# A change to a kernel

A Trainium2 kernel in raw Bass. Each change is traced through the code before it is run; then its result is given, and at the end why.

## The inputs

From the reference program:

~~~python
D_MODEL = 1024
BATCH = 1
SEQ = 512
DEPTH = 1
HEAD_DIM = 64
N_SB_HEADS = 8
N_FOX_HEADS = 8
SB_WIDTH = N_SB_HEADS * HEAD_DIM
FOX_WIDTH = N_FOX_HEADS * HEAD_DIM
MIX_WIDTH = SB_WIDTH + FOX_WIDTH
IN_WIDTH = 3 * SB_WIDTH + 3 * FOX_WIDTH + N_FOX_HEADS
D_FF = 2816
BLOCK_Q = 128
N_MOD = 9
EPS = 1e-6
CHUNK = 64
N_META = 16
Q_BLOCK = 128
GLA_HEADS = 4
GLA_DK = 64
GLA_DV = 128
GLA_GATE_RANK = 16
GLA_TAU = 16.0
GLA_QK = GLA_HEADS * GLA_DK
GLA_VW = GLA_HEADS * GLA_DV
MLA_HEADS = 4
MLA_Q_RANK = 256
MLA_KV_RANK = 128
MLA_NOPE = 128
MLA_ROPE = 64
MLA_V = 128
MLA_OUT = MLA_HEADS * MLA_V
ROPE_BASE = 10000.0
D_MIX = GLA_VW + MLA_OUT
IN_WIDTHS = (GLA_QK, GLA_QK, GLA_VW, GLA_VW, GLA_GATE_RANK, MLA_Q_RANK, MLA_KV_RANK, MLA_ROPE)
D_IN = sum(IN_WIDTHS)
N_GROUPS = 8
EXPERTS_PER_GROUP = 8
N_EXPERTS = N_GROUPS * EXPERTS_PER_GROUP
TOP_K = 2
D_EXPERT = 512
MOE_BLOCK = 128
_drawn_inputs = setup_inputs
def setup_inputs(seed=0):
    out = dict(first_inputs(seed))
    for name, value in second_inputs(seed + 1).items():
        if name != "x":
            out[name + "_2"] = value
    return out
def setup_inputs(seed=0):
    import zlib
    import numpy as np
    out = dict(_drawn_inputs(seed))
    spreads = {}
    factors = {'g_ffn1': 4.005,
     'g_mix': 2.908,
     'g_q': 6.484,
     'g_k': 7.056,
     'g_ffn2': 4.01,
     'mix_norm_2': 3.181,
     'gla_b_a_2': 2.67,
     'gla_out_norm_2': 4.666,
     'mla_q_norm_2': 8.0,
     'mla_kv_norm_2': 8.0,
     'ffn_norm_2': 2.772,
     'router_group_b_2': 6.252,
     'router_expert_b_2': 21.369,
     'final_norm_2': 7.98}
    for name, (base, spread) in spreads.items():
        noise = np.random.default_rng([zlib.crc32(name.encode()), seed]).standard_normal(out[name].shape)
        drawn = base * np.exp(spread * noise) if base else spread * noise
        out[name] = jnp.asarray(drawn.astype(out[name].dtype))
    for name, factor in factors.items():
        out[name] = (out[name] * factor).astype(out[name].dtype)
    return out
~~~

## The kernel

This version passes the check below. Parts that the changes do not touch are left out, as marked.

~~~python
from contextlib import ExitStack
import numpy as np
import concourse.bass as bass
from concourse import mybir
ALU = mybir.AluOpType
ACT = mybir.ActivationFunctionType
F32 = mybir.dt.float32
I32 = mybir.dt.int32
U32 = mybir.dt.uint32
AX_X = mybir.AxisListType.X
P = 128
D = 1024
KC = D // P
# ... lines 14 to 20 left out
N_SLOT = 6
SLOT = 4096
# ... lines 23 to 46 left out
NG, NE = 8, 64
DE = 512
CAP = 32
QUAD = 4
# ... lines 51 to 53 left out
NT = SEQ // P
# ... lines 55 to 94 left out
        self.filled = [0] * N_SLOT
        self.freed = [1] * N_SLOT
    def take(self, s, dmas, times=1):
        before = (self.filled[s], self.freed[s])
# ... lines 99 to 101 left out
def build(nc, a, out):
    ctx = ExitStack()
    with ctx:
        def sb(name, shape, dt=F32):
            return ctx.enter_context(nc.sbuf_tensor(name, shape, dt))
        def sem(name):
            return ctx.enter_context(nc.semaphore(name))
        slots = sb("slots", [P, N_SLOT * SLOT])
        ring = [slots[:, SLOT * s:SLOT * (s + 1)] for s in range(N_SLOT)]
        extra = sb("extra", [P, SLOT])
# ... lines 112 to 122 left out
        ps = ctx.enter_context(nc.psum_tensor("ps", [P, 8, 512], F32))
        def const(name):
            at, n = CONST[name]
            return cst[:, at:at + n]
# ... lines 127 to 129 left out
        ident, ones = const("ident"), const("ones")
# ... lines 131 to 165 left out
        filled = [sem(f"filled{s}") for s in range(N_SLOT)]
# ... lines 167 to 248 left out
        qr = ring[0][:, 2048:3072].rearrange("p (h t) -> p h t", h=GH // 2)
        kn = [gk[:, 0], gk[:, 1], aL, part(9296, TOK)]
        mv = ring[3][:, 0:2560].rearrange("p (t n) -> p t n", t=5)
        PB = [tmp[:, j, :] for j in range(2)]
        mPT = big[:, 0:640].rearrange("p (b q) -> p b q", b=5)
        glst = sb("glst", [P, 64])
        w_a2 = ring[1][0:16, 2304:2560]
        w_qb = ring[1][:, 2560:4096].rearrange("p (k n) -> p k n", k=2)
        w_kvb = ring[2][:, 0:1024]
        h2 = part(0, 4096).rearrange("p (t d) -> p t d", t=NT)
        u2 = part(4096, 4096).rearrange("p (t d) -> p t d", t=NT)
        turned = [part(9216 + D * j, D).rearrange("p (k t) -> p k t", k=KC) for j in range(2)]
        picked_rows = [part(10240 + 256 * j, 256) for j in range(2)]
        gain_row = part(8192, D)
        wr = ring[3][:, 2560:2560 + KC * 72].rearrange("p (k n) -> p k n", k=KC)
        bias_row = ring[3][:, 3200:3272]
# ... lines 265 to 268 left out
        mo = xT[:, :, :].rearrange("p k t -> p (k t)")
        xsT = mo[:, 0:1024].rearrange("p (k s) -> p k s", k=KC)
        ys = mo[:, 1024:2048]
        mo2 = hT[:, :, :].rearrange("p k t -> p (k t)")
        sg = [part(9216 + 512 * j, 512)[0:CAP] for j in range(2)]
        hrow = [mo2[0:CAP, 2432 + 512 * j:2944 + 512 * j] for j in range(2)]
        hid = [mo2[:, 3456 + P * j:3456 + P * (j + 1)].rearrange("p (c s) -> p c s", c=4) for j in range(2)]
        gate_rows = mo2[:, 3712:4224].rearrange("p (t m) -> p t m", t=NT)
        picked = [mo[:, 2048 + 512 * k:2560 + 512 * k].rearrange("p (t s) -> p t s", t=NT) for k in range(2)]
        quad_hot = mo[:, 3072:3584].rearrange("p (t s) -> p t s", t=NT)
        gate_hot = mo[:, 3584:4096].rearrange("p (t s) -> p t s", t=NT)
        s_rn = sem("mean_square_ready")
# ... lines 281 to 283 left out
        def scratch(*shape):
            n = 1
            for m in shape:
                n *= m
            ap = rb[:, at[0]:at[0] + n]
            at[0] += n
            if len(shape) == 1:
                return ap
            names = "abcd"[:len(shape)]
            return ap.rearrange("p (" + " ".join(names) + ") -> p " + " ".join(names),
# ... lines 294 to 299 stand in the diff
        rx = scratch(NT * NG + NT)
        pick = scratch(NT, NG, 8)
        Mk = [scratch(NT, NE) for _ in range(2)]
        Mh = scratch(NT, NE)
        Mc = scratch(NT, NE)
        slot = scratch(NT, NE)
        cnt, nblk, blk_end = (scratch(NE) for _ in range(3))
        pos = scratch(NT, 2)
        n_quad = scratch(1)
        expert_col = scratch(1)
        quad_no = scratch(MAX_QUADS)
        assert at[0] <= 2432
        sq_row = part(9216 + 512, D)
        first_hot = part(10752, 512).rearrange("p (t j s) -> p t j s", t=NT, j=QUAD)
# ... lines 314 to 344 left out
        s_xr = sem("residual_turned")
        s_xrc = sem("residual_copied")
        s_h2 = sem("mixed_ready")
        s_un = sem("normed_row_ready")
# ... lines 349 to 351 left out
        s_lgc = sem("router_weights_and_logits_scaled")
        s_pkc = sem("first_rows_copied")
        s_rx = sem("router_exp")
        s_M = sem("router_onehot_ready")
        s_rk = sem("ranks_done")
        s_pos = sem("router_rows_ready")
        s_tb = sem("tables_done")
        s_be = sem("block_expert_ready")
        s_bet = sem("block_expert_turned")
        s_row = sem("gain_in")
        s_xt = sem("expert_in_picked")
        s_xtc = sem("expert_in_ready")
        s_mg = sem("expert_gate_done")
        s_mu = sem("expert_up_done")
        s_my = sem("expert_down_done")
        s_eg = sem("expert_sigmoid_ready")
        s_hd = sem("expert_hidden_ready")
        s_ha = sem("expert_hidden_rows_ready")
# ... lines 370 to 382 left out
        def w2(n):
            return ring[ITEM_SLOT[n]][:, 0:KC * ITEMS2[n][1]].rearrange("p (k n) -> p k n", k=KC)
        A_LOW = 16
        ROPE_AT = 3 * P
        UNITS = [(3, ROPE_AT, ROPE + A_LOW, True, kr[0:ROPE, :]), (3, 2 * P, P, True, kv),
# ... lines 388 to 390 left out
                 (1, 0, CAP, None, gv[0:META, 0]), (1, 0, P, None, gv[:, 1]), (1, 0, P, None, gv[:, 2]),
# ... lines 392 to 401 left out
        MLA_PARTS = [(p, kind, 2 * p + j) for p in range(GH // 2) for kind, j in ((0, 0), (1, 0), (2, 0), (0, 1), (2, 1))]
# ... lines 403 to 408 left out
        def unit_psum(n):
            b = unit_bank(n)
            _, _, m, wide, _ = UNITS[n]
# ... lines 412 to 416 left out
        MLA_UNITS = [(h, t) for h in range(GH) for t in (3, 0, 2, 1)]
        def mla_at(un):
            return 1024 * (un % 2) + (512 - META if MLA_UNITS[un][1] == NT - 1 else 0)
        def mla_z(un):
            _, t = MLA_UNITS[un]
# ... lines 422 to 434 left out
        N_ITEM = FC // 2
        N_DOWN = KC // 2
        HALF = SEQ // 2
        N_PROD = 7
# ... lines 439 to 463 left out
        SUMS = 4 * (N_ITEM + N_DOWN)
        TOKEN_SUMS = 9
# ... lines 466 to 483 left out
        accs = [acc, acc_2[:, :]]
        spent = cst[:, CONST["resets"][0]:CONST["resets"][0] + 5 * DE].rearrange("p (k n) -> p k n", k=5)
        EARLY = 3
        early_gate = [spent[:, k, :] for k in range(5)] + [tmp[:, b, 0:DE] for b in range(2)] + [acc_2[:, :]]
# ... lines 488 to 493 stand in the diff
            return (q[0], q[1] - 1)
        def behind(q):
            return (q[0], q[1] + 1)
        block = ctx.enter_context(nc.Block())
        @block.sync
        def _(sp):
            u = Uses()
            sp.dma_start(cst[:, 0:n_first], a["const"][:, 0:n_first]).then_inc(s_in, 16)
            xin = ring[5][:, :].rearrange("p (t d) -> p t d", t=4)
# ... lines 503 to 506 left out
            sp.dma_start(ring[4][0:META, 0:D], a["meta_tokens_2"]).then_inc(s_meta, 16)
# ... lines 508 to 511 left out
            def mod_item(m):
                sp.dma_start(ring[2][:, :].rearrange("p (k n) -> p k n", k=KC),
                             w_mod[:, :, (MOD_FIRST + m) * 512:(MOD_FIRST + m + 1) * 512]).then_inc(s_mw, 16)
            for s in range(MOD_FIRST):
                sp.wait_ge(freed[s], u.take(s, 1)[1])
                sp.dma_start(ring[s][:, :].rearrange("p (k n) -> p k n", k=2), w_mod[:, 2 * s:2 * s + 2, 0:MOD_FIRST * 512])\
                    .then_inc(filled[s], 16)
            def ffn(r):
# ... lines 520 to 522 left out
                def gate_up(n):
                    for g, w in enumerate((wg, wu)):
                        sp.dma_start(gu_view(n % 2)[:, g], w[:, :, n * 256:(n + 1) * 256]).then_inc(s_gw[n % 2], 16)
                def down(d):
                    sp.dma_start(down_view(d), wd[:, :, d * 256:(d + 1) * 256]).then_inc(s_dw[d % 2], 16)
                for n in range(2):
                    sp.wait_ge(freed[n], u.take(n, 0, 0)[1])
                    gate_up(n)
# ... lines 531 to 546 left out
                if r == 0:
                    sp.dma_start(cst[:, n_first:], a["const"][:, n_first:]).then_inc(s_late, 16)
# ... lines 549 to 556 left out
            def pair_weights(p):
# ... lines 558 to 561 left out
                for w in range(3):
                    sp.dma_start(view[:, :, w], w_in[:, :, at + w * 512:at + w * 512 + P]).then_inc(filled[s], 16)
# ... lines 564 to 568 left out
            for n, s in enumerate((4, 5)):
                sp.wait_ge(freed[s], u.take(s, 1)[1])
                sp.dma_start(ring[s][:, :].rearrange("p (f n) -> p f n", f=4), w_o[:, 4 * n:4 * n + 4, :])\
                    .then_inc(filled[s], 16)
            u.take(0, 0)
            ffn(1)
            for n in (3, 0, 2, 1):
# ... lines 576 to 580 left out
                if n == 3:
                    sp.dma_start(w2(n)[:, :, ROPE_AT + ROPE:], w_in2[:, :, c0:c0 + A_LOW]).then_inc(filled[slot_n], 16)
                    sp.dma_start(w2(n)[:, :, 0:ROPE_AT + ROPE], w_in2[:, :, c0 + A_LOW:c0 + w]).then_inc(filled[slot_n], 16)
                else:
                    sp.dma_start(w2(n), w_in2[:, :, c0:c0 + w]).then_inc(filled[slot_n], 16)
                if n == 3:
                    sp.wait_ge(freed[1], u.take(1, 5)[1])
                    sp.dma_start(w_a2, a["gla_w_a2_2"][0]).then_inc(filled[1], 16)
                    for k in range(2):
                        rows = a["mla_w_qb_2"][0][k * P:(k + 1) * P, :].rearrange("p (h n) -> p h n", h=GH)
                        sp.dma_start(w_qb[:, k, 0:GH * P].rearrange("p (h n) -> p h n", h=GH), rows[:, :, 0:P]).then_inc(filled[1], 16)
                        sp.dma_start(w_qb[:, k, GH * P:].rearrange("p (h n) -> p h n", h=GH), rows[:, :, P:]).then_inc(filled[1], 16)
            sp.wait_ge(freed[2], u.take(2, 1)[1])
            sp.dma_start(w_kvb, a["mla_w_kvb_2"][0]).then_inc(filled[2], 16)
# ... lines 595 to 597 left out
            sp.dma_start(bias_row, a["router_bias"].to_broadcast([P, NG + NE])).then_inc(s_late, 16)
            for n, s in enumerate((4, 5)):
                sp.wait_ge(freed[s], u.take(s, 1)[1])
                sp.dma_start(ring[s][:, :].rearrange("p (f n) -> p f n", f=4), w_out2[:, 4 * n:4 * n + 4, :])\
                    .then_inc(filled[s], 16)
            experts = [[a[f"expert_w_{n}_2"][0].rearrange("e (p k) n -> e p (k n)", p=P) for n in ("gate", "up")],
                       a["expert_w_down_2"][0].rearrange("e (p f) n -> e p (f n)", p=P)]
            def gate_or_up(j, n, e):
                sp.dma_start(ring[3 * j + n][:, :], experts[0][n][bass.ds(e, 1)].rearrange("e p n -> (e p) n"))\
                    .then_inc(filled[3 * j + n], 16)
            def down_rows(j, e):
                sp.dma_start(ring[3 * j + 2][:, :], experts[1][bass.ds(e, 1)].rearrange("e p n -> (e p) n"))\
                    .then_inc(filled[3 * j + 2], 16)
            u.take(0, 0)
# ... lines 612 to 620 stand in the diff
            sp.dma_start(spent, early[0][:, 0:5]).then_inc(s_early, 16)
            sp.dma_start(tmp[:, :, 0:DE], early[0][:, 5:7]).then_inc(s_early, 16)
            sp.dma_start(acc_2[:, :], early[0][:, 7]).then_inc(s_early, 16)
            sp.dma_start(eb[:, :, :], early[1][:, 0:2]).then_inc(s_early, 16)
# ... lines 625 to 644 stand in the diff
            n_pairs = sp.value_load(pairs_ix[0:1, 0:1], min_val=NE // 2, max_val=2 * MAX_QUADS)
            def gate_up_in(j, block):
                e = sp.value_load(expert_ix[0:1, bass.ds(block, 1)], min_val=0, max_val=NE - 1)
                for n, done in enumerate((s_mg, s_mu)):
                    sp.wait_ge(done, block + 1)
                    gate_or_up(j, n, e)
            def down_in(j, block):
                e = sp.value_load(expert_ix[0:1, bass.ds(block, 1)], min_val=0, max_val=NE - 1)
                sp.wait_ge(s_my, block + 1)
                down_rows(j, e)
            sp.dma_start(gain_row, a["final_norm_2"].to_broadcast([P, D])).then_inc(s_row, 16)
# ... lines 656 to 663 left out
            for t in range(NT):
                sp.wait_ge(s_fin, t + 1)
                sp.dma_start(out[0, t * P:(t + 1) * P, :], h2[:, t, :]).then_inc(s_out, 16)
            sp.wait_ge(s_out, 16 * NT)
        @block.tensor
        def _(pe):
# ... lines 670 to 674 left out
            xin = ring[5][:, :].rearrange("p (t d) -> p t d", t=4)
# ... lines 676 to 682 left out
            for k in range(KC):
                last = nc.tensor.transpose(ps[:, 1, k * META:(k + 1) * META], ring[4][0:META, k * P:(k + 1) * P],
# ... lines 685 to 689 left out
            def first_norm_sum(n):
                pe.wait_ge(s_sq, n + 1)
                mm(ps[:, 0, :], ones, tmp[:, n % 2, META:TOK], start=(n == 0), stop=(n == KC - 1)).then_inc(s_ss, 1)
            def norm_sum(r):
# ... lines 694 to 697 left out
                for b, (t0, w) in enumerate(HALVES[r]):
                    mm(ps[:, b, 0:w], ones, tmp[:, 1, t0:t0 + w], start=False, stop=True).then_inc(s_ss, 1)
# ... lines 700 to 702 left out
            for s in range(MOD_FIRST):
                pe.wait_ge(filled[s], u.take(s, 1)[0] + 16)
# ... lines 705 to 724 left out
            def gate_up(r, n):
                w = gu_view(n % 2)
                x_bank, y_bank, z_bank = block_banks(n + 1)
                low, high = w[:, :, 0:4, :], w[:, :, 4:8, :]
                def product(bank, lhs, rhs, first=False):
                    for g in range(2):
                        for k in range(4):
                            if n == 0 and first and g == 0 and bank is not y_bank:
                                pe.wait_ge(s_hn, normed_count(2 * r, 0, k + (0 if bank is x_bank else 4)))
                            last = mm(bank[:, g], lhs[:, g, k], rhs[:, k], start=(first and g == 0 and k == 0), stop=(k == 3),
                                      skip_group_check=True)
                    last.then_inc(s_pr, 1)
                sums, copies = SUMS * r + 4 * n, 4 * (N_ITEM * r + n)
                pe.wait_ge(s_gw[n % 2], gu_filled(r, n))
                if n >= 2:
                    pe.wait_ge(s_hid, 4 * (N_ITEM * r + n - 1))
                product(x_bank, low[..., 0:P], tok_block(0, 0), True)
                product(z_bank, high[..., 0:P], tok_block(1, 0), True)
                def mod_turns():
                    for m in MODS[n - 1]:
                        pe.wait_ge(s_macc, m + 1)
                        mod_turn(m)
                if r == 0 and n == N_ITEM - 1:
                    mod_turns()
                pe.wait_ge(s_snap, copies + 1)
                pe.wait_ge(s_ws, sums + 2)
                if n == 0:
                    pe.wait_ge(s_ts, TOKEN_SUMS * r + 2)
                product(x_bank, gu_sum(1), tok_sum(1))
                product(y_bank, gu_sum(0), tok_sum(0), True)
                pe.wait_ge(s_snap, copies + 2)
                pe.wait_ge(s_ws, sums + 3)
                if n == 0:
                    pe.wait_ge(s_ts, TOKEN_SUMS * r + 3)
                product(x_bank, low[..., P:2 * P], tok_block(0, 1))
                pe.wait_ge(s_snap, copies + 3)
                pe.wait_ge(s_ws, sums + 4)
                product(y_bank, gu_sum(2), tok_block(1, 1))
                if r == 0 and 0 < n < N_ITEM - 1:
                    mod_turns()
                pe.wait_ge(s_snap, copies + 4)
                if n == 0:
                    pe.wait_ge(s_ts, TOKEN_SUMS * r + 4)
                product(x_bank, high[..., P:2 * P], tok_sum(2))
            def down(r, d):
# ... lines 770 to 775 left out
                sums, added, hidden, tokens = SUMS * r + 4 * (N_ITEM + d), N_PROD * (N_DOWN * r + d), 4 * N_ITEM * r, TOKEN_SUMS * r + 4
                pe.wait_ge(s_dw[d % 2], down_filled(r, d))
                if d == 0:
                    pe.wait_ge(s_hid, hidden + 4 * N_ITEM - 3)
# ... lines 780 to 782 left out
                if d == 0:
                    pe.wait_ge(s_hid, hidden + 4 * N_ITEM)
# ... lines 785 to 858 left out
            def first_half(n):
                pe.wait_ge(filled[PAIR_SLOT[n]], pair_have[n])
# ... lines 861 to 866 left out
                else:
# ... lines 868 to 876 left out
                    mm(ps[:, 7, :], const("head_ones"), eb[:, 0, :], start=True, stop=True).then_inc(s_qss, 1)
            def second_half(n):
                if n < 4:
                    project(n, 1, 7, 4, KC).then_inc(s_k, 1)
                else:
                    pe.wait_ge(s_qsq, 2 * (n - 4) + 2)
                    pe.wait_ge(s_qstd, 2 * (n - 4) + 1)
                    mm(ps[:, 7, :], const("head_ones"), eb[:, 1, :], start=True, stop=True).then_inc(s_qss, 1)
# ... lines 885 to 896 left out
            pe.wait_ge(filled[PAIR_SLOT[0]], pair_have[0])
# ... lines 898 to 913 left out
            for h in range(N_HEAD):
# ... lines 915 to 925 left out
                elif h < 15:
                    if h == 13:
                        for n, s in enumerate((4, 5)):
                            pe.wait_ge(filled[s], u.take(s, 1)[0] + 16)
# ... lines 930 to 948 left out
            def unit(n):
                it, c0, m, wide, _ = UNITS[n]
                if n == 0 or UNITS[n - 1][0] != it:
# ... lines 952 to 954 left out
                    pe.wait_ge(filled[ITEM_SLOT[it]], u.take(ITEM_SLOT[it], n_dma)[0] + 16 * n_dma)
# ... lines 956 to 980 left out
            def decay_product():
                pe.wait_ge(filled[1], u.take(1, 5)[0] + 80)
# ... lines 983 to 1042 left out
            def gla_sum(h):
                pe.wait_ge(s_gsq, h + 1)
                mm(ps[:, 2 * (h % 2), :], ones, osq[h % 2], start=True, stop=True).then_inc(s_gss, 1)
            def mla_unit(n):
# ... lines 1047 to 1052 left out
                for k in range(2 if kind < 2 else 1):
# ... lines 1054 to 1057 left out
                    else:
                        if h == 0:
                            pe.wait_ge(filled[2], u.take(2, 1)[0] + 16)
# ... lines 1061 to 1153 left out
            for n, s in enumerate((4, 5)):
                pe.wait_ge(filled[s], u.take(s, 1)[0] + 16)
            wo = [ring[s][:, :].rearrange("p (f n) -> p f n", f=4) for s in (4, 5)]
            def turn_mixed(t):
                b = 4 * (t % 2)
                for g in range(2):
                    pe.wait_ge(s_h2, 2 * t + g + 1)
                    for k in range(4):
                        last = nc.tensor.transpose(ps[:, b + g, k * P:(k + 1) * P],
                                                   h2[:, t, g * 512 + k * P:g * 512 + (k + 1) * P], ident)
                    last.then_inc(s_ut, 1)
            def logits(t):
                b = 4 * (t % 2)
                if t == 0:
                    u.take(3, 0)
                    pe.wait_ge(s_lgc, 1)
# ... lines 1170 to 1174 left out
            for t in range(NT):
# ... lines 1176 to 1178 left out
                elif t == 1:
# ... lines 1180 to 1186 left out
                last.then_inc(s_xr, 1)
# ... lines 1188 to 1191 left out
                if t >= 2:
                    pe.wait_ge(s_lgc, t)
                for g in range(2):
# ... lines 1195 to 1197 left out
                    last.then_inc(s_xr, 1)
# ... lines 1199 to 1202 left out
            turn_mixed(NT - 1)
            logits(NT - 1)
            pe.wait_ge(s_lgc, NT + 1)
            pe.drain().then_inc(freed[3], 1)
# ... lines 1207 to 1215 stand in the diff
                        last = mm(flat[:, 2048 + k * P:2048 + (k + 1) * P], u2[:, t, k * P:(k + 1) * P],
                                  hot[:, t, :], start=(t == 0), stop=(t == NT - 1))
                last.then_inc(s_xt, 1)
            def pick_first(b):
                if b == 0:
                    pe.wait_ge(s_pos, 1)
                if b >= 2:
                    pe.wait_ge(s_xtc, b - 1)
                for t in range(NT):
                    for g in range(4):
                        last = mm(ps[g * CAP:(g + 1) * CAP, 4 + b % 2, 0:256], first_hot[:, t, b, :], u2[:, t, g * 256:(g + 1) * 256],
# ... lines 1227 to 1231 left out
                    last = nc.tensor.transpose(ps[:, 4 + b % 2, 256 + c * P:256 + (c + 1) * P],
                                               picked_rows[b % 2][:, c * P:(c + 1) * P], ident)
                last.then_inc(s_ut, 1)
            pe.drain().then_inc(s_mg, 2)
# ... lines 1236 to 1241 stand in the diff
                    pe.wait_ge(s_xtc, i + 1)
                elif i == 0:
                    pe.wait_ge(s_xtc, value(q, 1, QUAD))
                m = i if start and i < 2 else (i + 1) % 2
                w = [[ring[3 * m + g][:, k * DE:(k + 1) * DE] for k in range(KC)] for g in range(2)]
# ... lines 1247 to 1252 stand in the diff
                for k in range(KC):
                    if k == KC - 1 and after_hidden:
                        pe.wait_ge(s_ha, value(q, 4, i))
                    for g in range(2):
                        for h in range(2):
                            at = 64 * g + 32 * h
                            last = mm(ps[at:at + CAP, j, 0:256], xsT[:, k, i * CAP:(i + 1) * CAP], w[g][k][:, 256 * h:256 * (h + 1)],
                                      start=(k == 0), stop=(k == KC - 1))
                        if k == KC - 1:
                            last.then_inc((s_mg, s_mu)[g], 1)
            def turn_hidden(j):
                for c in range(4):
                    last = nc.tensor.transpose(ps[:, 6 + j, c * CAP:(c + 1) * CAP], hrow[j].rearrange("p (m c) -> p c m", c=4)[:, c, :],
                                               ident[0:CAP, 0:CAP])
                last.then_inc(s_ta, 1)
            def down(i, q, third=False):
                j = i % 2
                pe.wait_ge(filled[3 * j + 2], value(q, 32, first[3 * j + 2] + 16 + 16 * (i // 2)))
                pe.wait_ge(s_hd, value(q, 4, i + 1))
                w = [ring[3 * j + 2][:, D * c:D * (c + 1)] for c in range(4)]
                if third:
                    w = [early_down] + w[1:]
                for c in range(4):
                    for g in range(4):
                        last = mm(ps[g * CAP:(g + 1) * CAP, 2 + j, 0:256], hid[j][:, c, :], w[c][:, g * 256:(g + 1) * 256],
                                  start=(c == 0), stop=(c == 3))
                last.then_inc(s_my, 1)
# ... lines 1280 to 1287 left out
                    if n >= 2:
                        pe.wait_ge(s_sum, value(q, 8, n - 1))
                    mm(ps[:, 4 + n % 2, :], gate_rows[:, n // 2, :], ys[:, n % 2 * 512:(n % 2 + 1) * 512], start=True,
                       stop=True).then_inc(s_cmb, 1)
            def quad(q, start=False, end=False):
# ... lines 1293 to 1302 stand in the diff
                else:
                    combine(before(q))
                turn_hidden(0)
                down(0, q)
                if start:
                    turn_first(3)
                    pe.wait_ge(s_pos, 2)
                    pe.wait_ge(s_bet, 2)
                gate_up(2, q, start=start)
# ... lines 1312 to 1316 left out
                gate_up(3, q, start=start)
# ... lines 1318 to 1320 left out
                if not end:
                    pe.wait_ge(s_oh, value(q, 1, 1))
                    pick_rows(quad_hot)
                    gate_up(0, behind(q))
                else:
                    pe.wait_ge(s_ha, value(q, 4, 4))
                    mm(ps[:, 7, 0:P], ident, ident, start=True, stop=True)
# ... lines 1328 to 1334 stand in the diff
            with pe.Fori(0, n_more) as i:
# ... lines 1336 to 1341 stand in the diff
            act.wait_ge(s_cols, 16)
            av(c_exp, col("c"), ACT.Exp, scale=-1.0).then_inc(s_act, 1)
            for t in (1, 3):
                act.wait_ge(s_tr, t + 1)
# ... lines 1346 to 1350 left out
            def norm_std(r):
# ... lines 1352 to 1355 left out
                for k in range(KC):
# ... lines 1357 to 1363 left out
                    elif k >= 2:
# ... lines 1365 to 1367 left out
                for b, (h0, w) in enumerate(HALVES[r]):
                    act.wait_ge(s_ss, KC - 1 + std_count(r, b))
                    av(rstd[:, h0:h0 + w], ps[:, b, 0:w], ACT.Ln, scale=1.0 / D, bias=eps_col[:, 0:1]).then_inc(s_lms, 1)
                    act.wait_ge(s_lms, std_count(r, b))
                    av(rstd[:, h0:h0 + w], rstd[:, h0:h0 + w], ACT.Exp, scale=-0.5).then_inc(s_std, 1)
            def norm_scaled(r):
# ... lines 1374 to 1377 left out
                for b, (t0, w) in enumerate(HALVES[r]):
# ... lines 1379 to 1383 left out
            def ffn(r):
                for n in range(N_ITEM):
                    x_bank, y_bank, _ = block_banks(n + 1)
# ... lines 1387 to 1425 left out
            def link(ins):
                ins.then_inc(s_act, 1)
                steps[0] += 1
                act.wait_ge(s_act, steps[0])
# ... lines 1430 to 1529 left out
            av(glst[:, 0:18].rearrange("p (c n) -> p c n", c=2), Sc[:, :, META - 1::CHUNK], ACT.Exp, scale=-1.0 / 16).then_inc(s_dx, 1)
# ... lines 1531 to 1557 left out
            def mla_unit_copy(n):
                _, kind, h = MLA_PARTS[n]
# ... lines 1560 to 1582 left out
            def mla_exp(un):
                n = META + P * (MLA_UNITS[un][1] + 1)
                act.wait_ge(s_mb, GH // 2 + un + 1)
                av(PB[un % 2][:, 0:n], mla_z(un), ACT.Exp, bias=glst[:, 20 + un % 2:21 + un % 2],
                   accum_out=glst[:, 22 + un % 2:23 + un % 2]).then_inc(s_me, 1)
# ... lines 1588 to 1593 left out
            for un in range(GH * NT):
                _, t = MLA_UNITS[un]
# ... lines 1596 to 1605 left out
            def row_root(t):
                act.wait_ge(s_h2, 2 * t + 2)
                av(u2[:, t, :], h2[:, t, :], ACT.Square, accum_out=glst[:, 48 + t:49 + t]).then_inc(s_rn, 1)
                act.wait_ge(s_rn, t + 1)
                av(glst[:, 52 + t:53 + t], glst[:, 48 + t:49 + t], ACT.Sqrt, scale=1.0 / D, bias=eps_col[:, 0:1]).then_inc(s_rnq, 1)
            for t in range(NT):
                b = 4 * (t % 2)
                act.wait_ge(s_xr, 3 * t + 1)
                av(h2[:, t, :].rearrange("p (b n) -> p b n", b=2), ps[:, b:b + 2, :], ACT.Copy).then_inc(s_xrc, 1)
# ... lines 1615 to 1627 left out
            def rows_in(q):
                act.wait_ge(s_xt, value(q, 1, QUAD))
# ... lines 1630 to 1633 left out
            def gate_sigmoid(i, q):
                j = i % 2
                act.wait_ge(s_mg, value(q, 4, i + 3))
# ... lines 1637 to 1639 left out
            def rows_out(i, q):
                act.wait_ge(s_my, value(q, 4, i + 3))
# ... lines 1642 to 1678 left out
            for t in range(NT):
                act.wait_ge(s_sum, value((n_more, 1), 8, 2 * t + 2))
                av(sq_row, h2[:, t, :], ACT.Square, accum_out=glst[:, 32 + t:33 + t]).then_inc(s_rn, 1)
                act.wait_ge(s_rn, NT + t + 1)
                av(glst[:, 36 + t:37 + t], glst[:, 32 + t:33 + t], ACT.Sqrt, scale=1.0 / D, bias=eps_col[:, 0:1]).then_inc(s_rnq, 1)
        @block.vector
        def _(dve):
# ... lines 1686 to 1688 left out
            def link(ins):
                ins.then_inc(vec_sem[0], 1)
                steps[0] += 1
                dve.wait_ge(vec_sem[0], steps[0])
# ... lines 1693 to 1701 left out
            v.tensor_copy(c_rep[:, :, :], c_act.unsqueeze(2).to_broadcast([P, KC, 32])).then_inc(s_cact, 1)
# ... lines 1703 to 1739 left out
            def gate_up_sum(r, n, i):
                w = gu_view(n % 2)
                done = SUMS * r + 4 * n
# ... lines 1743 to 1748 left out
                elif i == 1:
                    dve.wait_ge(s_ws, done + 1)
# ... lines 1751 to 1755 left out
                else:
                    dve.wait_ge(s_ws, done + 2)
# ... lines 1758 to 1773 left out
            def hidden(r, n, j, tile, half, src):
                dve.wait_ge(s_sig, 4 * (N_ITEM * r + n) + j + 1)
                dst = aT[:, 2 * n + tile, HALF * half:HALF * (half + 1)]
                link(v.tensor_tensor(dst, src[:, 0], dst, ALU.mult))
                v.tensor_tensor(dst, src[:, 1], dst, ALU.mult).then_inc(s_hid, 1)
            def down_weight_sum(r, d, i):
                w = down_view(d)
                done = SUMS * r + 4 * (N_ITEM + d)
# ... lines 1782 to 1785 left out
                elif i == 1:
                    dve.wait_ge(s_ws, done + 1)
# ... lines 1788 to 1792 left out
                else:
                    dve.wait_ge(s_ws, done + 2)
# ... lines 1795 to 1929 left out
                    last = v.tensor_tensor(diag, diag, const("after"), ALU.add)
# ... lines 1931 to 1940 left out
            def turned_out(h):
                dve.wait_ge(s_pt, h + 1)
                if h < 8:
                    v.tensor_tensor(PT[:, 0:4, :], ps[:, 3, :].rearrange("p (b q) -> p b q", b=4),
                                    const("strict_t").unsqueeze(1).to_broadcast([P, 4, P]), ALU.mult).then_inc(s_ptc, 1)
# ... lines 1946 to 2076 left out
            def gla_mask(h):
                dve.wait_ge(s_at2, h + 1)
                v.tensor_tensor(attS[h % 2], ps[:, 2 * (h % 2), :].rearrange("p (b c) -> p b c", b=4),
                                const("chunk_causal").unsqueeze(1).to_broadcast([P, 4, P]), ALU.mult).then_inc(s_atm, 1)
# ... lines 2081 to 2110 left out
            def mla_max(un):
                _, t = MLA_UNITS[un]
# ... lines 2113 to 2115 left out
                v.tensor_reduce(glst[:, 20 + un % 2:21 + un % 2], mla_z(un), AX_X, ALU.max, negate=True).then_inc(s_mb, 1)
            def mla_probs(un):
# ... lines 2118 to 2120 left out
                v.tensor_scalar(PB[un % 2][:, 0:n], PB[un % 2][:, 0:n], glst[:, 24 + un % 2:25 + un % 2], None, ALU.mult).then_inc(s_mp, 1)
# ... lines 2122 to 2133 left out
            v.tensor_tensor(wr, wr, col("ffn_norm_2").unsqueeze(2).to_broadcast([P, KC, 72]), ALU.mult).then_inc(s_lgc, 1)
            def mixed(t, g):
                b = 4 * (t % 2) + 2 + g
                dve.wait_ge(s_xrc, t + 1)
                dve.wait_ge(s_xr, 3 * t + 2 + g)
                v.tensor_tensor(h2[:, t, g * 512:(g + 1) * 512], ps[:, b, :], h2[:, t, g * 512:(g + 1) * 512],
                                ALU.add).then_inc(s_h2, 1)
            def scaled_logits(t):
                dve.wait_ge(s_rnq, t + 1)
                link(v.reciprocal(glst[:, 56 + t:57 + t], glst[:, 52 + t:53 + t]))
                dve.wait_ge(s_lg, t + 1)
                v.scalar_tensor_tensor(out=lg[:, t, :], in0=ps[:, 4 * (t % 2) + 2, 0:72], scalar=glst[:, 56 + t:57 + t],
                                       in1=bias_row, op0=ALU.mult, op1=ALU.add).then_inc(s_lgc, 1)
            def normed_row(t):
                if t == 0:
                    dve.wait_ge(s_row, 16)
                v.scalar_tensor_tensor(out=u2[:, t, :].rearrange("p (k m) -> p m k", k=KC), in0=h2[:, t, :].rearrange("p (m k) -> p m k", k=KC),
                                       scalar=glst[:, 56 + t:57 + t], in1=gain_row.rearrange("p (m k) -> p m k", k=KC),
                                       op0=ALU.mult, op1=ALU.mult).then_inc(s_un, 1)
            for t in range(NT):
                mixed(t, 0)
                if t:
                    scaled_logits(t - 1)
                    normed_row(t - 1)
# ... lines 2158 to 2162 left out
            dve.wait_ge(s_lgc, NT + 1)
            glog, elog = lg[:, :, 0:NG], lg[:, :, NG:72]
            rank8 = const("rank8").unsqueeze(1).to_broadcast([P, NT, 8])
            def wide(ap):
                return ap.unsqueeze(2).to_broadcast([P, NT, 8])
            def best(src, top, hot):
                link(v.tensor_reduce(top, src, AX_X, ALU.max))
                link(v.tensor_tensor(t8, src, wide(top), ALU.is_equal))
                link(v.tensor_tensor(t8, t8, rank8, ALU.mult))
                link(v.tensor_reduce(t1, t8, AX_X, ALU.max))
                link(v.tensor_tensor(hot, t8, wide(t1), ALU.is_equal))
            best(glog, gtop, ghot)
            link(v.tensor_tensor(pick, elog.rearrange("p t (g e) -> p t g e", g=NG),
                                 ghot.unsqueeze(3).to_broadcast([P, NT, NG, 8]), ALU.mult))
            link(v.tensor_reduce(el, pick.rearrange("p t g e -> p t e g"), AX_X, ALU.add))
            best(el, top1, hot1)
            link(v.scalar_tensor_tensor(out=el, in0=hot1, scalar=-1e30, in1=el, op0=ALU.mult, op1=ALU.add))
            best(el, top2, hot2)
            def group_wide(out, hot):
# ... lines 2182 to 2187 stand in the diff
            for t in range(2, NT):
                last = v.tensor_tensor(Mc[:, t, :], Mc[:, t - 1, :], Mh[:, t, :], ALU.add)
# ... lines 2190 to 2204 stand in the diff
                j = i % 2
                dve.wait_ge(s_eg, value(q, 4, i + 1))
                for h in range(2):
                    last = v.tensor_tensor(sg[j][:, 256 * h:256 * (h + 1)], ps[CAP * h:CAP * (h + 1), j, 0:256],
                                           sg[j][:, 256 * h:256 * (h + 1)], ALU.mult)
                if n == 0:
                    link(last)
                else:
                    step(last, q, n)
                dve.wait_ge(s_mu, value(q, 4, i + 3))
                for h in range(2):
# ... lines 2216 to 2221 stand in the diff
                link(v.scalar_tensor_tensor(out=nblk, in0=cnt, scalar=float(CAP * m), in1=nblk, op0=ALU.is_gt, op1=ALU.add))
            link(v.tensor_tensor_scan(blk_end, ones[:, 0:NE], nblk, float(NE), ALU.mult, ALU.add))
            link(v.tensor_scalar(cnt, blk_end, const("block_no"), None, ALU.is_le))
            link(v.tensor_reduce(expert_col, cnt, AX_X, ALU.add))
            v.tensor_scalar(expert_col, expert_col, const("block_self"), float(NE - 1), ALU.add, ALU.min).then_inc(s_be, 1)
            link(v.tensor_scalar(quad_no[0:1, :], const("block_first")[0:1, 0:MAX_QUADS], float(QUAD) / CAP, 1.0, ALU.mult, ALU.add))
            link(v.tensor_scalar(quad_no[0:1, :], quad_no[0:1, :], blk_end[0:1, NE - 1:NE], None, ALU.is_le))
# ... lines 2229 to 2234 stand in the diff
            first_slot = const("block_first")
            link(v.tensor_tensor(nblk, blk_end, nblk, ALU.subtract))
            link(v.tensor_scalar(nblk, nblk, -1.0, float(CAP), ALU.add, ALU.mult))
            link(v.tensor_tensor(nblk, nblk, first_slot, ALU.subtract))
            link(v.scalar_tensor_tensor(out=slot, in0=rank, scalar=float(CAP), in1=nblk.unsqueeze(1).to_broadcast([P, NT, NE]),
                                        op0=ALU.is_ge, op1=ALU.mult))
            link(v.tensor_tensor(slot, rank, slot, ALU.add))
            link(v.tensor_tensor(slot, slot, first_slot.unsqueeze(1).to_broadcast([P, NT, NE]), ALU.add))
            for k in range(2):
# ... lines 2244 to 2250 stand in the diff
            link(v.scalar_tensor_tensor(out=gsum, in0=e2, scalar=1.0, in1=gsum, op0=ALU.add, op1=ALU.mult))
            link(v.reciprocal(gates[:, :, 0], gsum))
            v.tensor_tensor(gates[:, :, 1], gates[:, :, 0], e2, ALU.mult)
            def pick_quad():
                for k in range(2):
                    last = v.tensor_tensor(picked[k], pos[:, :, k].unsqueeze(2).to_broadcast([P, NT, P]),
                                           const("iota").unsqueeze(1).to_broadcast([P, NT, P]), ALU.is_equal)
# ... lines 2258 to 2262 left out
            n_more = dve.value_load(pairs_ix[0:1, 1:2], min_val=NE // QUAD - 2, max_val=MAX_QUADS - 2)
# ... lines 2264 to 2268 left out
            def hidden_in(i, q):
                j = i % 2
                dve.wait_ge(s_ta, value(q, 4, i + 1))
                v.tensor_copy(hid[j].rearrange("p c s -> p (c s)"), ps[:, 6 + j, 0:4 * CAP]).then_inc(s_hd, 1)
            def add_rows(q, t):
                for g in range(2):
                    n = 2 * t + g
                    dve.wait_ge(s_cmb, value(q, 8, n + 1))
                    v.tensor_tensor(h2[:, t, g * 512:(g + 1) * 512], ps[:, 4 + g, :], h2[:, t, g * 512:(g + 1) * 512],
                                    ALU.add).then_inc(s_sum, 1)
            def quad(q, start=False, end=False):
# ... lines 2280 to 2283 left out
                hidden(1, q, 2)
                for k in range(2):
                    last = v.tensor_tensor(picked[k], picked[k], gates[:, :, k].unsqueeze(2).to_broadcast([P, NT, P]), ALU.mult)
# ... lines 2287 to 2289 left out
                hidden(2, q, 4)
# ... lines 2291 to 2305 left out
            def final_row(t):
                dve.wait_ge(s_rnq, NT + t + 1)
                link(v.reciprocal(glst[:, 40 + t:41 + t], glst[:, 36 + t:37 + t]))
                if t == 0:
                    dve.wait_ge(s_row, 32)
# ... lines 2311 to 2336 left out
~~~

## The check

Each version is built for the chip and then run in the instruction-level simulator with its race detector on. The run must end, and the outputs must be finite and agree with the reference within bounds. A version can fail by a data race, a semaphore race, a deadlock, NaN or inf, wrong values, a read of memory that it has not written, or a refusal by the build. The simulator fills memory that was never written with NaN and refuses most reads of bytes that still belong to an earlier tile.

## Change 1, to the kernel above

~~~diff
--- before.py
+++ after.py
@@ -294,6 +294,7 @@
                                 **{c: m for c, m in zip(names[1:], shape[1:])})
         lg = scratch(NT, 72)
         t8, ghot, hot1, hot2, el, hots = (scratch(NT, 8) for _ in range(6))
+        first_hots = scratch(NT, QUAD)
         first_off = scratch(NT, QUAD)
         first_rank = scratch(NT, QUAD)
         t1, gtop, top1, top2, gsum = (scratch(NT) for _ in range(5))
@@ -488,6 +489,8 @@
         early_up = [eb[:, b, :] for b in range(2)] + [rstd[:, 0:DE]] + [extra[:, DE * k:DE * (k + 1)] for k in range(KC - EARLY)]
         early_down = extra[:, DE * (KC - EARLY):DE * (KC - EARLY) + D]
         s_early = sem("third_block_weights_in")
+        zero_gate = [mo[:, D + DE * k:D + DE * (k + 1)] for k in range(6)] + [extra[:, SLOT - DE:SLOT], mo2[:, 3712:3712 + DE]]
+        s_zero = sem("first_block_gate_in")
         def value(q, each, more):
             return q[0] * each + (q[1] * each + more)
         def before(q):
@@ -612,9 +615,9 @@
             first = [u.take(s, 1)[1] for s in range(N_SLOT)]
             sp.wait_ge(s_mo, GH * NT)
             sp.dma_start(gain_row, a["ffn_norm_2"].to_broadcast([P, D])).then_inc(s_row, 16)
-            for n in range(2):
+            for n, e in ((0, 3), (1, 0)):
                 sp.wait_ge(freed[n], first[n])
-                gate_or_up(0, n, 0)
+                gate_or_up(0, n, e)
             sp.wait_ge(freed[2], first[2])
             down_rows(0, 0)
             early = [experts[0][n][2].rearrange("p (k n) -> p k n", k=KC) for n in range(2)]
@@ -625,20 +628,25 @@
             sp.dma_start(rstd[:, 0:DE], early[1][:, 2]).then_inc(s_early, 16)
             sp.dma_start(extra[:, 0:DE * (KC - EARLY)], experts[0][1][2][:, EARLY * DE:]).then_inc(s_early, 16)
             sp.dma_start(early_down, experts[1][2][:, 0:D]).then_inc(s_early, 16)
+            zero = experts[0][0][0]
+            sp.dma_start(zero_gate[6], zero[:, 6 * DE:7 * DE]).then_inc(s_zero, 16)
+            sp.wait_ge(s_xr, 3 * (NT - 1) + 1)
+            sp.dma_start(mo[:, D:D + 6 * DE], zero[:, 0:6 * DE]).then_inc(s_zero, 16)
+            sp.wait_ge(s_xr, 3 * NT)
+            sp.dma_start(zero_gate[7], zero[:, 7 * DE:8 * DE]).then_inc(s_zero, 16)
             sp.wait_ge(freed[4], first[4])
             gate_or_up(1, 1, 1)
             sp.wait_ge(freed[5], first[5])
             down_rows(1, 1)
             sp.wait_ge(freed[3], first[3])
             gate_or_up(1, 0, 1)
-            for n, done in enumerate((s_mg, s_mu)):
-                sp.wait_ge(done, 3)
-                gate_or_up(0, n, 3)
-            sp.wait_ge(s_my, 3)
-            sp.dma_start(ring[2][:, D:], experts[1][2][:, D:]).then_inc(filled[2], 16)
+            sp.wait_ge(s_mu, 3)
+            gate_or_up(0, 1, 3)
             for n, done in enumerate((s_mg, s_mu)):
                 sp.wait_ge(done, 4)
                 gate_or_up(1, n, 4)
+            sp.wait_ge(s_my, 3)
+            sp.dma_start(ring[2][:, D:], experts[1][2][:, D:]).then_inc(filled[2], 16)
             sp.wait_ge(s_my, 4)
             down_rows(1, 3)
             sp.wait_ge(s_bet, 2)
@@ -1207,9 +1215,19 @@
             for n in range(6):
                 mm(ps[:, n % 2, :], ident, ones.unsqueeze(1).to_broadcast([P, 4, P]), start=True, stop=True)
             pe.wait_ge(s_M, 1)
-            mm(ps[:, 7, 0:NT * NE], const("strict_t"), Mh.rearrange("p t e -> p (t e)"), start=True, stop=True, skip_group_check=True)
-            mm(ps[:, 7, NE:(NT + 1) * NE], ones, Mc.rearrange("p t e -> p (t e)"), start=False, stop=True,
-               skip_group_check=True).then_inc(s_rk, 1)
+            mm(ps[:, 6, 0:NT * QUAD], const("strict_t"), first_hots.rearrange("p t e -> p (t e)"), start=True, stop=True,
+               skip_group_check=True)
+            for t in range(NT - 1):
+                last = mm(ps[:, 6, (t + 1) * QUAD:NT * QUAD], ones, first_hots[:, t, :].unsqueeze(1).to_broadcast([P, NT - 1 - t, QUAD]),
+                          start=False, stop=True, skip_group_check=True)
+            last.then_inc(s_rk, 1)
+            def ranks_in_tile():
+                pe.wait_ge(s_M, 2)
+                mm(ps[:, 7, 0:NT * NE], const("strict_t"), Mh.rearrange("p t e -> p (t e)"), start=True, stop=True,
+                   skip_group_check=True)
+            def ranks_before_tile():
+                mm(ps[:, 7, NE:(NT + 1) * NE], ones, Mc.rearrange("p t e -> p (t e)"), start=False, stop=True,
+                   skip_group_check=True).then_inc(s_rk, 1)
             def pick_rows(hot):
                 for k in range(KC):
                     for t in range(NT):
@@ -1236,6 +1254,7 @@
             pe.drain().then_inc(s_mu, 2)
             pe.drain().then_inc(s_my, 2)
             first = [u.take(s, 1)[0] for s in range(N_SLOT)]
+            first[0] -= 16
             def gate_up(i, q, after_hidden=True, start=False):
                 j = i % 2
                 if start:
@@ -1247,6 +1266,10 @@
                 if start and i == 2:
                     pe.wait_ge(s_early, 112)
                     w = [early_gate, early_up]
+                elif start and i == 0:
+                    pe.wait_ge(s_zero, 48)
+                    pe.wait_ge(filled[1], first[1] + 16)
+                    w = [zero_gate, w[1]]
                 else:
                     for g in range(2):
                         pe.wait_ge(filled[3 * m + g], value(q, 32, first[3 * m + g] + (16 if start and i < 2 else (0, 16, 16, 32)[i])))
@@ -1293,10 +1316,10 @@
                 if start:
                     pick_first(1)
                     turn_first(1)
+                gate_up(1, q, start=start)
+                if start:
                     pe.wait_ge(s_be, 1)
                     nc.tensor.transpose(ps[0:1, 3, 0:P], expert_col, ident).then_inc(s_tb, 1)
-                gate_up(1, q, start=start)
-                if start:
                     pick_first(2)
                     pick_first(3)
                     turn_first(2)
@@ -1328,7 +1351,9 @@
                 turn_hidden(1)
                 down(3, q)
             pick_first(0)
+            ranks_in_tile()
             turn_first(0)
+            ranks_before_tile()
             gate_up(0, (0, 0), False, start=True)
             quad((0, 0), start=True)
             n_more = pe.value_load(pairs_ix[0:1, 1:2], min_val=NE // QUAD - 2, max_val=MAX_QUADS - 2)
@@ -1336,6 +1361,15 @@
                 quad((i, 1))
             quad((n_more, 1), end=True)
             combine((n_more, 1))
+        @block.gpsimd
+        def _(pool):
+            t = NT - 1
+            pool.wait_ge(s_row, 16)
+            pool.wait_ge(s_lgc, NT + 1)
+            nc.gpsimd.scalar_tensor_tensor(out=u2[:, t, :].rearrange("p (k m) -> p m k", k=KC),
+                                           in0=h2[:, t, :].rearrange("p (m k) -> p m k", k=KC), scalar=glst[:, 56 + t:57 + t],
+                                           in1=gain_row.rearrange("p (m k) -> p m k", k=KC), op0=ALU.mult, op1=ALU.mult)\
+                .then_inc(s_un, 1)
         @block.scalar
         def _(act):
             av = nc.scalar.activation
@@ -2182,6 +2216,15 @@
                 return v.tensor_tensor(out.rearrange("p t (g e) -> p t g e", g=NG), ghot.unsqueeze(3).to_broadcast([P, NT, NG, 8]),
                                        hot.unsqueeze(2).to_broadcast([P, NT, NG, 8]), ALU.mult)
             link(v.tensor_tensor(hots, hot1, hot2, ALU.add))
+            v.tensor_tensor(first_hots, hots[:, :, 0:QUAD], ghot[:, :, 0:1].to_broadcast([P, NT, QUAD]), ALU.mult).then_inc(s_M, 1)
+            dve.wait_ge(s_M, 1)
+            link(v.tensor_scalar(first_off, first_hots, -1024.0, 1024.0, ALU.mult, ALU.add))
+            dve.wait_ge(s_un, NT)
+            dve.wait_ge(s_rk, 1)
+            link(v.tensor_tensor(first_rank, ps[:, 6, 0:NT * QUAD].rearrange("p (t e) -> p t e", t=NT), first_off, ALU.add))
+            v.tensor_tensor(first_hot, first_rank.unsqueeze(3).to_broadcast([P, NT, QUAD, CAP]),
+                            const("iota")[:, 0:CAP].unsqueeze(1).unsqueeze(1).to_broadcast([P, NT, QUAD, CAP]),
+                            ALU.is_equal).then_inc(s_pos, 1)
             link(group_wide(Mh, hots))
             v.tensor_copy(Mc[:, 0, :], Mh[:, 0, :])
             link(v.tensor_tensor(Mc[:, 1, :], Mh[:, 0, :], Mh[:, 1, :], ALU.add))
@@ -2190,15 +2233,7 @@
                 if t < NT - 1:
                     link(last)
             last.then_inc(s_M, 1)
-            v.tensor_scalar(first_off, Mh[:, :, 0:QUAD], -1024.0, 1024.0, ALU.mult, ALU.add)
-            normed_row(NT - 1)
-            dve.wait_ge(s_un, NT)
-            dve.wait_ge(s_rk, 1)
             rank = ps[:, 7, 0:NT * NE].rearrange("p (t e) -> p t e", t=NT)
-            link(v.tensor_tensor(first_rank, rank[:, :, 0:QUAD], first_off, ALU.add))
-            v.tensor_tensor(first_hot, first_rank.unsqueeze(3).to_broadcast([P, NT, QUAD, CAP]),
-                            const("iota")[:, 0:CAP].unsqueeze(1).unsqueeze(1).to_broadcast([P, NT, QUAD, CAP]),
-                            ALU.is_equal).then_inc(s_pos, 1)
             v.tensor_tensor(rx[:, NT * NG:NT * NG + NT], top2, top1, ALU.subtract)
             v.tensor_tensor(rx[:, 0:NT * NG].rearrange("p (t n) -> p t n", t=NT), glog, wide(gtop), ALU.subtract).then_inc(s_rx, 1)
             def hidden(i, q, n):
@@ -2216,6 +2251,7 @@
                     last = v.tensor_tensor(hrow[j][:, 256 * h:256 * (h + 1)], ps[64 + CAP * h:64 + CAP * (h + 1), j, 0:256],
                                            sg[j][:, 256 * h:256 * (h + 1)], ALU.mult)
                 last.then_inc(s_ha, 1)
+            dve.wait_ge(s_rk, 2)
             link(v.tensor_copy(cnt, ps[:, 7, NT * NE:(NT + 1) * NE]))
             link(v.tensor_scalar(nblk, cnt, float(CAP), None, ALU.is_gt))
             for m in range(2, SEQ // CAP):
@@ -2229,6 +2265,7 @@
             link(v.tensor_reduce(n_quad[0:1, :], quad_no[0:1, :], AX_X, ALU.add))
             v.tensor_scalar(pairs_ix[0:1, 0:1], n_quad[0:1, :], 2.0, None, ALU.mult)
             v.tensor_scalar(pairs_ix[0:1, 1:2], n_quad[0:1, :], -2.0, None, ALU.add).then_inc(s_bet, 1)
+            hidden(0, (0, 0), 0)
             for k, hot in enumerate((hot1, hot2)):
                 last = group_wide(Mk[k], hot)
             link(last)
@@ -2244,7 +2281,6 @@
                 link(v.tensor_tensor(Mk[k], Mk[k], slot, ALU.mult))
                 link(v.tensor_reduce(pos[:, :, k], Mk[k], AX_X, ALU.add))
             v.tensor_copy(fox_s[:, 14:15], eps_col[:, 0:1]).then_inc(s_pos, 1)
-            hidden(0, (0, 0), 0)
             dve.wait_ge(s_rx, 2)
             link(v.tensor_reduce(gsum, rx[:, 0:NT * NG].rearrange("p (t n) -> p t n", t=NT), AX_X, ALU.add))
             e2 = rx[:, NT * NG:NT * NG + NT]
~~~

### Trace

1. The hunks, in order.
- H1: new scratch `first_hots` (NT×QUAD) in `rb`.
- H2: `zero_gate` over `mo[:, 1024:4096]`, `extra[:, 3584:4096]` and `mo2[:, 3712:4224]`; new semaphore `s_zero`.
- H3: ring[0] first receives the gate of expert 3, ring[1] the up of expert 0.
- H4: three DMAs bring expert 0's gate into `zero_gate`; the reload of ring[0] goes; the ring[2] reload moves behind the expert 4 loads.
- H5: ranks of the first quad in PSUM bank 6; the full ranks in bank 7 split into two functions.
- H6: `first[0] -= 16` on PE.
- H7: block 0 takes `zero_gate`, waits on `s_zero` and `filled[1]`.
- H8: the `expert_col` transpose moves behind `gate_up(1)`.
- H9: calls of `ranks_in_tile` and `ranks_before_tile`.
- H10: a new GpSimd block forms `u2[:, 3, :]` with `scalar_tensor_tensor`.
- H11 and H12: DVE forms `first_hots`, `first_off`, `first_rank`, `first_hot` earlier; `normed_row(NT - 1)` leaves DVE.
- H13: `dve.wait_ge(s_rk, 2)`.
- H14 and H15: `hidden(0, (0, 0), 0)` moves earlier.

2. H1. SEQ 512 gives NT = 4, so growth is 16 words against `assert at[0] <= 2432`. MAX_QUADS is left out, so the total cannot be formed.

3. H10, legality. The operands `u2`, `h2`, `glst` and `gain_row` are all SBUF, so the ban on PSUM for GpSimd is not touched. Whether this instruction form exists on GpSimd, the Trainium skill does not say; no finding rests on it.

4. H10, reads. Who writes each input, and does a wait cover it?
- `gain_row`: the SP DMA with `then_inc(s_row, 16)`, met by `pool.wait_ge(s_row, 16)`. The second DMA on `s_row` comes after `s_bet` ≥ 2, far later.
- `s_lgc` counts 1 from the scaling of `wr`, then 1 for each `scaled_logits(t)`; NT + 1 = 5 is the completion of `scaled_logits(3)`, the value PE and DVE also wait for.
- `glst[:, 59:60]`: `link(v.reciprocal(...))` in `scaled_logits(3)` completes before the increment is issued.
- `h2[:, 3, :]`: ACT's `row_root(3)` waits for `s_h2` ≥ 8, and `scaled_logits(3)` waits for `s_rnq` ≥ 4.
- The write of `u2[:, 3, :]`: ACT's Square writes the same bytes, and completes (`act.wait_ge(s_rn, t + 1)`) before `s_rnq` rises.
The data side is ordered throughout.

5. H10, the increment. `s_un` formerly had one incrementer, DVE, in the order t = 0, 1, 2, 3. The loop prints `scaled_logits(t - 1)` then `normed_row(t - 1)`: trip 1 issues row 0, trip 2 row 1, trip 3 `mixed(3, 0)`, `scaled_logits(2)`, `normed_row(2)`. Lines 2158 to 2162, which should hold `scaled_logits(3)`, are left out. The pool increment follows the completion of `scaled_logits(3)`. Does that imply that `normed_row(2)` has completed? The Trainium skill, PSUM — Partial Sum Buffer, states that the VectorE queue is strict FIFO, and the `link` on the reciprocal makes DVE wait for a later instruction's completion before the increment of `s_lgc`. The only printed wait is `dve.wait_ge(s_un, NT)`, value 4, which needs all four increments whatever their order. No ambiguity in that wait.

6. H11. `first_hots` is written with `then_inc(s_M, 1)`; `dve.wait_ge(s_M, 1)` precedes its read. PE's `pe.wait_ge(s_M, 1)` now means `first_hots`, and 2 means `Mh` and `Mc`. The second increment is issued after DVE itself waited for the first. `ghot[:, :, 0:1]` times `hots[:, :, 0:4]` equals the old `Mh[:, :, 0:QUAD]`. In bank 6, `strict_t` writes columns 0:16 with start; t = 0 adds tile 0 to columns 4:16, t = 1 tile 1 to 8:16, t = 2 tile 2 to 12:16. The bits are set there, so the sums are the prefix counts. DVE reads after `s_rk` ≥ 1. Bank 6 is free of the logits read by `pe.wait_ge(s_lgc, NT + 1)`; its next writer `turn_hidden(0)` lies behind `pe.wait_ge(s_pos, 1)`.

7. H9, H12, H13. `rank` and `cnt` read bank 7 only after `dve.wait_ge(s_rk, 2)`. Between the two rank matmuls stands `turn_first(0)`, writing bank 4, which leaves the bits of bank 7 alone. Is there a cycle? PE: `pick_first(0)` needs `s_pos` 1, given by DVE after `s_rk` 1; `s_M` 2 follows on DVE with no PE wait; `s_rk` 2 needs `s_M` 2 and `turn_first(0)`. The chain is open. `first_hot` still follows `s_un` ≥ 4, so `pick_first` reads a finished `u2`.

8. H3, H4, H6, counts on `filled[0]`. With F the value from `take`, old loads gave F+16 (expert 0), F+32 (expert 3), F+48 next. New loads give F+16 (expert 3), F+32 next. Block 3 has m = 0 and waits `first[0]` + 32 = F+16, block 5 waits `first[0]` + 48 = F+32. Both agree. `filled[1]` keeps its two loads, the second behind `s_mu` ≥ 3. The next load into ring[0], block 5, waits `s_mg` ≥ 6, past block 3. The moved ring[2] load keeps `s_my` ≥ 3; `s_mg` and `s_mu` ≥ 4 come from `gate_up(1)`, which PE issues before `down(0)` and which needs nothing later from SP.

9. H2, H4, earlier users of `zero_gate`. `mo` is `xT`, `mo2` is `hT`. `s_xr` counts three per tile: 10 is the first increment of tile 3, 12 the last. ACT copies the banks after the first into `h2`, and DVE adds the banks after the other two, which fits a turn of `xT` and a product on `hT`. The PE bodies are left out. The waits match those last reads. `extra[:, 3584:4096]` begins where `early_down` (2560 to 3584) ends, and is loaded beside the other `extra` loads. `s_zero` is waited only at 48, the full total.

10. H14, later users. `mo[:, 1024:4096]` holds `ys`, `picked`, `quad_hot`, `gate_hot`; `mo2[:, 3712:4224]` is `gate_rows`. Can DVE write `picked` while block 0 still reads `zero_gate`? `hidden(0, (0, 0), 0)` stands before `pick_quad` and waits for `s_eg` ≥ 1, behind `s_mg` ≥ 3, and for `s_mu` ≥ 3. The gate matmuls are then complete. `ys` follows `s_my` ≥ 3, and `gate_rows` comes later still. Hazard closed.

11. H8, H14, cycle and neighbours. `hidden(0)` follows the DVE increment of `s_be` and the first one of `s_bet`, and needs `gate_up(0)`, which PE issues first. `gate_up(1)` waits for `s_ha` ≥ 1 from `hidden(0)`, which no longer stands behind any wait on `s_tb`. The transpose into bank 3 still precedes `pe.wait_ge(s_bet, 2)` and `down(1)`. After `hidden(0)`, `group_wide(Mk[k], hot)` reads only finished tiles; `step` counts sit in lines left out.

12. Weighing. No printed line yields a race, a wrong count or a cycle. The open points are the acceptance of `scalar_tensor_tensor` on GpSimd, which no rule at hand refuses, the scratch total, and a second incrementer on `s_un`. The riskiest new access is the DMA into `mo[:, D:D + 6 * DE]`, closed before by `sp.wait_ge(s_xr, 3 * (NT - 1) + 1)` and after by `dve.wait_ge(s_mu, value(q, 4, i + 3))`. The forecast is a pass, with a refusal of the GpSimd instruction as the likeliest alternative.

Verdict before the run: it passes the check (chance of passing: 50 in 100).

### Result

The version was refused by the build.

~~~text
ValueError: I-5736: Engine Pool is invalid for TensorScalarPtr instruction. Must be DVE. A scalar_tensor_tensor runs only on the Vector engine (DVE), and the compiler refuses the program. Use nc.vector.scalar_tensor_tensor
  line 2370, in kernel: build(nc, args, out)
  line 1364, in build: @block.gpsimd
  line 1369, in _: nc.gpsimd.scalar_tensor_tensor(out=u2[:, t, :].rearrange("p (k m) -> p m k", k=KC),
~~~

## Trying a fix

The message refuses the one instruction of the new `block.gpsimd`: `nc.gpsimd.scalar_tensor_tensor` lowers to TensorScalarPtr, and in this form Pool is invalid because a `scalar_tensor_tensor` runs only on DVE. Steps 3 and 12 left this acceptance open. H10 set it off by moving the last `normed_row` from DVE to Pool with its opcode unchanged. The other printed uses are issued through `v`. A repair that keeps the row on Pool has to form `h2` times `glst[:, 59:60]` times `gain_row` from instructions that Pool runs, with a completion wait or an explicit drain between them, and still add 1 to `s_un`. Two `tensor_tensor` multiplications with the scalar broadcast do so in the old rounding order. Returning the row to DVE would undo the purpose of the hunk.

~~~diff
--- before.py
+++ after.py
@@ -492,4 +492,5 @@
         zero_gate = [mo[:, D + DE * k:D + DE * (k + 1)] for k in range(6)] + [extra[:, SLOT - DE:SLOT], mo2[:, 3712:3712 + DE]]
         s_zero = sem("first_block_gate_in")
+        s_last = sem("last_row_scaled")
         def value(q, each, more):
             return q[0] * each + (q[1] * each + more)
@@ -1367,8 +1368,9 @@
             pool.wait_ge(s_row, 16)
             pool.wait_ge(s_lgc, NT + 1)
-            nc.gpsimd.scalar_tensor_tensor(out=u2[:, t, :].rearrange("p (k m) -> p m k", k=KC),
-                                           in0=h2[:, t, :].rearrange("p (m k) -> p m k", k=KC), scalar=glst[:, 56 + t:57 + t],
-                                           in1=gain_row.rearrange("p (m k) -> p m k", k=KC), op0=ALU.mult, op1=ALU.mult)\
-                .then_inc(s_un, 1)
+            row = u2[:, t, :].rearrange("p (k m) -> p m k", k=KC)
+            nc.gpsimd.tensor_tensor(row, h2[:, t, :].rearrange("p (m k) -> p m k", k=KC),
+                                    glst[:, 56 + t:57 + t].unsqueeze(2).to_broadcast([P, P, KC]), ALU.mult).then_inc(s_last, 1)
+            pool.wait_ge(s_last, 1)
+            nc.gpsimd.tensor_tensor(row, row, gain_row.rearrange("p (m k) -> p m k", k=KC), ALU.mult).then_inc(s_un, 1)
         @block.scalar
         def _(act):
~~~

Pool now issues only `tensor_tensor`, an operation the Trainium skill's GPSIMD page describes for that engine. The wait on `s_last` orders the two writes of the row, and `s_un` still reaches NT only after the second. All operands stay in SBUF, and the in-place view matches element for element. Risks are the doubly broadcast scalar and a fault elsewhere in the change: the build stopped before the DVE block, and no race check has run. A pass is likelier than not. Chance of passing: 77 in 100.

The patched version passed the check.

The run confirms that Pool accepts two `tensor_tensor` multiplications, the first with the broadcast `glst` column, and that the outputs stay within bounds; the patched version was not run on a chip. The patch cures the fault. The row stays off DVE, at the price of one more Pool instruction, one semaphore and one wait. No run left out `s_last`, so the need for that wait is not shown, and no hunk was tested alone.

## Why change 1 failed

The rule comes from the build's message: an instruction form has to be legal on the engine that issues it, and a `scalar_tensor_tensor` is legal on DVE alone. Before the change the expression stood in `normed_row`, issued as `v.scalar_tensor_tensor` inside `@block.vector`, for every row, the last one included.

On a chip. The build refuses this version, so no program exists and nothing reaches a chip.

The trace in hindsight. Step 3 stood on the faulty line and let it go with "no finding rests on it". It checked the memory of the operands, not the pairing of instruction and engine. Step 12 then took silence for consent, "which no rule at hand refuses", and forecast a pass that needed the form to be legal.

The printed code gave a signal: every other printed `scalar_tensor_tensor` is issued through `v` in `@block.vector`, and the diff adds the `@block.gpsimd` block new. That is a reason for doubt, not a proof; step 12 did name this refusal as the likeliest alternative.

The scratch total that step 2 left open is settled as well: the build had passed `assert at[0] <= 2432` when it reached the Pool block. Steps 4 and 5 hold for the data and the count of `s_un`, and the patched version keeps both waits and the single Pool increment of `s_un`. The "no longer" in step 11 has no support: no printed line waits on `s_tb`, before the change or after it.

To carry over. When a change moves an instruction to another engine, check that the instruction form exists on that engine before tracing its waits: `scalar_tensor_tensor` is VectorE only, while GpSimd took two `tensor_tensor` instructions, the scalar broadcast in the first, with a semaphore between them.
